# A change to a kernel

A Trainium2 kernel in raw Bass. Each change is traced through the code before it is run; then its result is given, and at the end why.

## The inputs

From the reference program:

~~~python
D_MODEL = 2048
BATCH = 1
SEQ = 256
DEPTH = 1
DEC_BATCH = 8
DEC_SEQ = 1
PAST_LEN = 2048
PAGE_SIZE = 128
POOL_WIDTH = D_MODEL // 2
POOL_WINDOWS = (2, 4, 8, 16)
N_POOL_GROUPS = len(POOL_WINDOWS)
POOL_GROUP = POOL_WIDTH // N_POOL_GROUPS
POOL_HIST = max(POOL_WINDOWS) - 1
CONV_WIDTH = D_MODEL // 2
CONV_K = 3
CONV_HIST = CONV_K - 1
D_FF = 4 * D_MODEL
IN_WIDTH = POOL_WIDTH + 3 * CONV_WIDTH + 2 * D_MODEL
N_ADA = 6
ALPHA = (2 * DEPTH) ** 0.25
BETA = (8 * DEPTH) ** -0.25
LN_EPS = 1e-5
kernel_name = "gated_pool_shortconv_deepnorm_adaln_step"
_drawn_inputs = setup_inputs
def setup_inputs(seed: int = 0) -> dict:
    key = jax.random.key(seed)
    ks = jax.random.split(key, 32)
    f32 = jnp.float32
    def nrm(k, shape, s):
        return jax.random.normal(k, shape, f32) * s
    d = {}
    d["x_prompt"] = nrm(ks[0], (BATCH, SEQ, D_MODEL), 1.0)
    d["x_sample"] = nrm(ks[1], (DEC_BATCH, DEC_SEQ, D_MODEL), 1.0)
    d["state_pool"] = nrm(ks[2], (DEPTH, DEC_BATCH, POOL_HIST, POOL_WIDTH), 1.0)
    d["state_conv"] = nrm(ks[3], (DEPTH, DEC_BATCH, CONV_HIST, CONV_WIDTH), 1.0)
    d["c_prompt"] = nrm(ks[4], (BATCH, D_MODEL), 1.0)
    d["c_sample"] = nrm(ks[5], (DEC_BATCH, D_MODEL), 1.0)
    d["w_ada"] = nrm(ks[6], (DEPTH, D_MODEL, N_ADA * D_MODEL), 0.3 * D_MODEL ** -0.5)
    d["b_ada"] = nrm(ks[7], (DEPTH, N_ADA * D_MODEL), 0.02)
    d["w_in"] = nrm(ks[8], (DEPTH, D_MODEL, IN_WIDTH), D_MODEL ** -0.5)
    d["pool_grp_w"] = nrm(ks[9], (DEPTH, N_POOL_GROUPS, POOL_GROUP, POOL_GROUP), POOL_GROUP ** -0.5)
    d["pool_scale"] = 1.0 + nrm(ks[10], (DEPTH, POOL_WIDTH), 0.1)
    d["conv_w"] = nrm(ks[11], (DEPTH, CONV_K, CONV_WIDTH), CONV_K ** -0.5)
    d["w_pool_up"] = nrm(ks[12], (DEPTH, POOL_WIDTH, D_MODEL), POOL_WIDTH ** -0.5)
    d["w_conv_up"] = nrm(ks[13], (DEPTH, CONV_WIDTH, D_MODEL), CONV_WIDTH ** -0.5)
    d["w_o"] = nrm(ks[14], (DEPTH, D_MODEL, D_MODEL), BETA * D_MODEL ** -0.5)
    d["ln1_g"] = 1.0 + nrm(ks[15], (DEPTH, D_MODEL), 0.05)
    d["ln1_b"] = nrm(ks[16], (DEPTH, D_MODEL), 0.02)
    d["w_ff1"] = nrm(ks[17], (DEPTH, D_MODEL, D_FF), D_MODEL ** -0.5)
    d["b_ff1"] = nrm(ks[18], (DEPTH, D_FF), 0.02)
    d["w_ff2"] = nrm(ks[19], (DEPTH, D_FF, D_MODEL), BETA * D_FF ** -0.5)
    d["b_ff2"] = nrm(ks[20], (DEPTH, D_MODEL), 0.02)
    d["ln2_g"] = 1.0 + nrm(ks[21], (DEPTH, D_MODEL), 0.05)
    d["ln2_b"] = nrm(ks[22], (DEPTH, D_MODEL), 0.02)
    return d
def setup_inputs(seed=0):
    import zlib
    import numpy as np
    out = dict(_drawn_inputs(seed))
    spreads = {}
    factors = {'pool_scale': 7.652, 'ln1_b': 2.88, 'b_ff1': 8.0, 'b_ff2': 8.0, 'ln2_b': 2.831}
    for name, (base, spread) in spreads.items():
        noise = np.random.default_rng([zlib.crc32(name.encode()), seed]).standard_normal(out[name].shape)
        drawn = base * np.exp(spread * noise) if base else spread * noise
        out[name] = __import__('jax').numpy.asarray(drawn.astype(out[name].dtype))
    for name, factor in factors.items():
        out[name] = (out[name] * factor).astype(out[name].dtype)
    return out
~~~

## The kernel

This version passes the check below. Parts that the changes do not touch are left out, as marked.

~~~python
from contextlib import ExitStack
import concourse.bass as bass
from concourse import mybir
F32 = mybir.dt.float32
F32R = mybir.dt.float32r
ALU = mybir.AluOpType
ACT = mybir.ActivationFunctionType
ds = bass.ds
P = 128
D = 2048
PROMPT = 256
NS = 8
TOK = PROMPT + NS
SEQS = 1 + NS
NT = D // P
# ... lines 16 to 23 left out
KC = 4
UC = 512
MT = UC // P
# ... lines 27 to 29 left out
BANKS = 4
AR = 2
ADA_UNITS = D // P // KC
GW = 512
PAIRS = 4
HU = 7
HW = 2 * UC
# ... lines 37 to 59 left out
X_FIRST = 2
V_PS, S_PS = 192, 336
SH1, SC1, GA1, SH2, SC2, GA2 = (NT * i for i in range(6))
SECTIONS = (GA1, SH2, SC2, GA2)
BLOCK = 32
C_AT = SEQS
GAP_ADA = 12
GAP_HELD = 5
GAP_FIRST, GAP_NEXT = 2, (5, 3, 2)
U2_ALL = KC + 3
LN_D = 3 + MT
C_ID, C_SEL = 0, 128
C_FIX = C_SEL + GROUP * SEQS
C_HIST = C_FIX + 64
C_ALL = C_HIST + 4 * NS
POOL_HI, POOL_LO, WIN, CONV_HI, MIX_LO = 0, 8, 16, 16, 24
Z, XC, BC, CC = 0, 8, 16, 24
MIX_HI, H_LO = 16, 16
V_AT = 32
def build_layer(nc, a, o):
    with ExitStack() as ctx:
        def sb(name, shape, dt=F32):
            return ctx.enter_context(nc.sbuf_tensor(name, shape, dt))
# ... lines 83 to 86 left out
        def sem(name):
            return ctx.enter_context(nc.semaphore(name))
# ... lines 89 to 96 left out
        Uf = sb("Uf", [P, 2 * NT, TOK])
        U = overlay("U", [P, 2 * NT, TOK], F32R, at_u)
# ... lines 99 to 102 left out
        PB = sb("PB", [P, 2 * NT, TOK])
        H = overlay("H", [P, 2 * NT, TOK], F32R, at_p)
# ... lines 105 to 108 left out
        ada = sb("ada", [P, 6 * NT, SEQS])
        at_c = here()
        c_t = sb("c_t", [P, NT, C_AT + 32])
        at_row = here()
        ada_row = sb("ada_row", [P, UC])
        cst = sb("cst", [P, C_ALL])
# ... lines 115 to 119 left out
        ident = cst[:, C_ID:C_ID + P]
# ... lines 121 to 131 left out
        first_ada = [[eight_tiles(PB, 8 * u) for u in range(ADA_UNITS)],
# ... lines 133 to 153 left out
        banks = ctx.enter_context(nc.psum_tensor("main", [P, BANKS, 512], F32))
        bank = [banks[:, i, :] for i in range(BANKS)]
        ps_ada = ctx.enter_context(nc.psum_tensor("ps_ada", [P, 512], F32))
        ps_adat = ctx.enter_context(nc.psum_tensor("ps_adat", [P, 512], F32))
        ps_a = ctx.enter_context(nc.psum_tensor("ps_a", [P, 512], F32))
        ps_b = ctx.enter_context(nc.psum_tensor("ps_b", [P, 512], F32))
        raw_landed = [sem(f"raw_landed{i}") for i in range(RAW)]
        ada_landed = [sem(f"ada_landed{i}") for i in range(AR)]
        quad_landed = [sem(f"quad_landed{i}") for i in range(AR)]
        first_landed = [sem(f"first_landed{i}") for i in range(2 * ADA_UNITS)]
        gap_landed = [sem(f"gap_landed{i}") for i in range(GAP_ADA)]
# ... lines 165 to 176 stand in the diff
        psum_free = sem("psum_free")
        ada_used = sem("ada_used")
        row_copied = sem("row_copied")
        adat_ready = sem("adat_ready")
        ada_ready = sem("ada_ready")
        section_ready = sem("section_ready")
        c_t_psum, c_t_ready = sem("c_t_psum"), sem("c_t_ready")
        vec_psum, vec_ready = sem("vec_psum"), sem("vec_ready")
        hist_psum, hist_copied, hist_ready = sem("hist_psum"), sem("hist_copied"), sem("hist_ready")
        more_vec_landed, more_x_landed = sem("more_vec_landed"), sem("more_x_landed")
        x_psum, x_ready = sem("x_psum"), sem("x_ready")
        zeroed = sem("zeroed")
        u_ready = sem("u_ready")
# ... lines 190 to 222 left out
        w_half = a["w_in"][0].rearrange("(h c p) n -> h p c n", c=2, p=P)
# ... lines 224 to 231 left out
        ps_scale = bank[2]
# ... lines 233 to 264 left out
        def _(sp):
            def load_main(s, n, src, size=US):
                sp.wait_ge(unit_split, slot_free(n))
                chunks = size // src.shape[-1]
                dst = raw[:, s, 0:size].rearrange("p (c n) -> p c n", c=chunks)
                sp.dma_start(dst, src).then_inc(raw_landed[s], 16)
            def load_ada(b, u, col):
                s = u % AR
                sp.wait_ge(ada_used, slot_free(ADA_UNITS * (b - 2) + u))
                sp.dma_start(ada_u[:, s], w_ada[u][:, :, ds(col, UC)]).then_inc(ada_landed[s], 16)
# ... lines 275 to 277 left out
            def load_quad(q, i, units):
                b, n0, spare = q * 4 + i, q * 16, 40 - q * 16
                for u in units:
                    if u < AR:
                        sp.wait_ge(ada_used, slot_free(ADA_UNITS * (b - 2) + u))
                        dst, landing = ada_raw[:, u, :], ada_landed[u]
                    else:
                        sp.wait_ge(part_done, done(n0 - 1))
                        sp.wait_ge(ada_used, slot_free(ADA_UNITS * (b - 2) + u - AR))
                        dst = quad_slot(spare, u - AR)
                        landing = quad_landed[u - AR]
                    if i < 2:
                        col = ((SH1, SC1)[i] + q * 4 + 4) * P
                        sp.dma_start(by_chunk(dst), w_ada[u][:, :, col:col + UC]).then_inc(landing, 16)
                    else:
                        k = (q - 1) * 8 + (i - 2) * 4 + u
                        sp.dma_start(dst, section_rows(k, GA1)).then_inc(landing, 16)
# ... lines 295 to 297 left out
            def load_section_pair(b, j, k0, section):
                for u in range(j + 1 - AR, j + 1):
                    s = u % AR
                    sp.wait_ge(ada_used, slot_free(ADA_UNITS * (b - 2) + u))
                    sp.dma_start(ada_raw[:, s, :], section_rows(k0 + u, section)).then_inc(ada_landed[s], 16)
            def load_first(b, u):
                for h, tile in enumerate((SH1, SC1)):
                    col = (tile + 2 * b) * P
                    sp.dma_start(first_ada[b][u][:, :, h * 2 * P:(h + 1) * 2 * P],
                                 w_ada[u][:, :, col:col + 2 * P]).then_inc(first_landed[ADA_UNITS * b + u], 16)
            def load_in(n):
                if n < 2 * HU:
                    load_main(n % RAW, n, w_half[n // HU][:, :, half_cols(n)])
                else:
                    load_main(n % RAW, n, w_in[0][:, :, n * UC:(n + 1) * UC])
            sp.dma_start(raw[0:SEQS - NS, 3, :], a["c_prompt"]).then_inc(c_landed, 16)
            sp.dma_start(raw[SEQS - NS:SEQS, 3, :], a["c_sample"]).then_inc(c_landed, 16)
            xp = a["x_prompt"][0].rearrange("(t p) n -> t p n", p=P)
            first = raw[:, 0, :].rearrange("p (c n) -> p c n", c=2)
            for h, tile, landing in ((1, SC1, scale_landed), (0, SH1, first_landed)):
# ... lines 318 to 324 stand in the diff
            load_in(1)
            load_in(2)
            sp.wait_ge(c_t_psum, 1)
            for u in range(ADA_UNITS - 1):
                load_first(1, u)
                load_in(3 + u)
            load_first(1, ADA_UNITS - 1)
            load_pair(2, 1, (SH1 + 4) * P)
            load_in(6)
            load_in(7)
            for t in range(2):
                sp.dma_start(x_rows[:, t, UC:D], xp[t][:, UC:D]).then_inc(rest_landed, 16)
# ... lines 337 to 376 left out
            def load_gap(k):
                if k in gap_after:
                    sp.wait_ge(ada_used, gap_used(gap_after[k]))
                elif k < 2:
                    sp.wait_ge(ada_used, gap_used(-1))
                elif k < GAP_HELD:
                    sp.wait_ge(part_done, done(U_WO - 1))
                else:
                    sp.wait_ge(part_done, done(U_FF - 1))
                sp.dma_start(gap_slot[k], section_rows(ADA_UNITS + k, GA2)).then_inc(gap_landed[k], 16)
# ... lines 387 to 424 left out
            for k, (t, c) in enumerate(y_part):
                cols = slice(c * UC, (c + 1) * UC)
# ... lines 427 to 432 left out
        def _(pool):
# ... lines 434 to 463 left out
            for g, s in enumerate(sums):
                two = slice(2 * g, 2 * g + 2)
# ... lines 466 to 469 left out
            for g, s in enumerate(sums):
                two = slice(2 * g, 2 * g + 2)
# ... lines 472 to 516 left out
            pool.wait_ge(ada_used, section_used(3))
# ... lines 518 to 524 left out
            pool.wait_ge(part_done, done(U_FF + 3 * 32 + 15))
# ... lines 526 to 528 left out
            for c in range(4):
                cols = slice(c * UC, (c + 1) * UC)
# ... lines 531 to 550 left out
        def _(act):
            def hi_part(s, nth, n, size=US):
                act.wait_ge(raw_landed[s], landed(nth))
                act.wait_ge(part_done, split_slot_free(n))
                nc.scalar.activation(w_hi[:, s % HL, 0:size], raw[:, s, 0:size], ACT.Copy).then_inc(hi_ready, 1)
            act.dma_start(cst[:, :], a["cst"]).then_inc(c_landed, 16)
            act.dma_start(x_sample, a["x_sample"][:, 0, :]).then_inc(x_landed, 16)
            xp = a["x_prompt"][0].rearrange("(t p) n -> t p n", p=P)
            for t in range(2):
                act.dma_start(x_rows[:, t, 0:X_FIRST * P], xp[t][:, 0:X_FIRST * P]).then_inc(x_landed, 16)
# ... lines 561 to 574 stand in the diff
            def copy_x(tiles):
                for t in tiles:
                    act.wait_ge(x_psum, t + 1)
                    src = bank[t][:, 0:PROMPT] if t < X_FIRST else x_bank[t % 2][:, 0:PROMPT]
                    if t in (X_FIRST, X_FIRST + 1):
                        src = ps_a[:, (t - X_FIRST) * PROMPT:(t - X_FIRST + 1) * PROMPT]
                    r = nc.scalar.copy(X[:, t, 0:PROMPT], src)
                    if t == 0:
                        r = copy_samples(slice(0, X_FIRST), bank[0][:, PROMPT:PROMPT + X_FIRST * NS])
                    if t == X_FIRST:
                        r = copy_samples(slice(X_FIRST, NT), ps_b[:, S_PS:S_PS + (NT - X_FIRST) * NS])
                    r.then_inc(x_ready, 1)
            def second_u():
                act.wait_ge(ada_ready, 2)
                for t in (2, 3):
                    nc.scalar.activation(Uf[:, KC + t, 0:PROMPT], X[:, t, 0:PROMPT], ACT.Identity,
                                         bias=ada[:, SH1 + t, 0:1], scale=ada[:, SC1 + t, 0:1])
# ... lines 592 to 628 stand in the diff
                hi_part((n + 1) % RAW, (n + 1) // RAW, n + 1)
                if n == 1:
                    copy_x(range(X_FIRST, KC))
                if n == 3:
                    act.wait_ge(hist_psum, 1)
                    nc.scalar.copy(vec[:, 0:P], ps_b[:, V_PS:V_PS + P])
                    nc.scalar.copy(vec[:, V_B2:V_ALL], ps_b[:, V_PS + P:V_PS + P + NT])
                    for g, w in enumerate(POOL_W):
                        nc.scalar.mul(hist_sum[:, 2 * g:2 * g + 2, :],
                                      ps_b[:, 2 * g * NS:2 * (g + 1) * NS].rearrange("p (t s) -> p t s", t=2), 1.0 / w)
# ... lines 639 to 646 stand in the diff
                    copy_x((2 * n - 12, 2 * n - 11))
                if n == 12:
                    copy_row(2, 3)
            with act.Fori(1, 3) as q:
                for i in range(4):
                    b = act.snap(q * 4 + i)
                    n0 = act.snap(q * 16 + i * 4)
                    for j in range(4):
                        if j == 3 and i == 1:
                            copy_row(q + 2, b)
                        hi_part((j + 1) % RAW, b + (j + 1) // 4, n0 + (j + 1))
            act.wait_ge(u_ready, 5)
# ... lines 659 to 681 left out
            def pooled_hi(h):
                act.wait_ge(yp_out, h + 1)
                t = 4 * h
                nc.scalar.copy(U[:, POOL_HI + t:POOL_HI + t + 4, :],
                               Uf[:, POOL_LO + t:POOL_LO + t + 4, :]).then_inc(yp_hi, 1)
# ... lines 687 to 689 left out
            def stage_state():
                act.wait_ge(state_psum, 1)
                nc.scalar.copy(zs[0:ALL_ROWS, 0:512], ps_a[0:ALL_ROWS, :]).then_inc(state_staged, 1)
                nc.scalar.copy(zs[0:ALL_ROWS, 512:1024], ps_b[0:ALL_ROWS, :]).then_inc(state_staged, 1)
# ... lines 694 to 721 left out
            def scale_y(t):
                nc.scalar.activation(X[:, t, 0:PROMPT], G[:, t, 0:PROMPT], ACT.Identity,
                                     scale=vec[:, V_G2 + t:V_G2 + t + 1]).then_inc(y_tiles, 1)
# ... lines 725 to 730 left out
            def std(l):
                if l:
# ... lines 733 to 735 left out
                    nc.scalar.activation(stat_t[g_part], off[g_part, 0:PROMPT], ACT.Identity,
                                         scale=stat_l[g_part]).then_inc(off_parts, 1)
# ... lines 738 to 746 left out
            def scale_u2(t):
                nc.scalar.activation(Uf[:, t + t // 4 * 4 + 4, 0:PROMPT], G[:, t, 0:PROMPT], ACT.Identity,
                                     bias=ada[:, SH2 + t, 0:1], scale=ada[:, SC2 + t, 0:1])
# ... lines 750 to 756 left out
            for k in range(2):
# ... lines 758 to 761 left out
                nc.scalar.copy(U[:, 8 + 2 * k:10 + 2 * k, :],
                               Uf[:, 12 + 2 * k:14 + 2 * k, :]).then_inc(u2_hi_ready, 1)
            for c in range(2, 4):
# ... lines 765 to 769 left out
                nc.scalar.copy(U[:, 8 * c:8 * c + 4, :], Uf[:, 8 * c + 4:8 * c + 8, :]).then_inc(u2_hi_ready, 1)
            def square(b, i):
# ... lines 772 to 775 left out
                nc.scalar.copy(H[:, 4 * i:4 * i + 4, :], r).then_inc(h_hi_ready, 1)
# ... lines 777 to 801 left out
            nc.scalar.activation(stat_t[b_part], rstd[b_part, 0:PROMPT], ACT.Identity,
                                 scale=stat_l[b_part]).then_inc(std_part, 1)
            act.wait_ge(col_ready, 1)
            for k in by_act:
                t, c = y_part[k]
                act.wait_ge(y_psum, k + 1)
                nc.scalar.activation(raw[:, t, c * UC:(c + 1) * UC], y_bank[k], ACT.Identity,
                                     scale=rcol[:, t:t + 1]).then_inc(y_by_act, 1)
                if k == 4:
                    act.wait_ge(ys_psum, 1)
                    nc.scalar.copy(raw[:, 2, 0:P], bank[0][:, 0:P]).then_inc(ys_copied, 1)
            t, c = y_part[by_act[-1]]
            act.wait_ge(y_by_act, len(by_act))
            act.dma_start(o["y_prompt"][0].rearrange("(t p) n -> t p n", p=P)[t][:, c * UC:(c + 1) * UC],
                          raw[:, t, c * UC:(c + 1) * UC]).then_inc(y_out, 16)
# ... lines 817 to 819 left out
        def _(dve):
            tt, ts, stt, cp = (nc.vector.tensor_tensor, nc.vector.tensor_scalar,
                               nc.vector.scalar_tensor_tensor, nc.vector.tensor_copy)
            def lo_part(s, n, size=US):
                dve.wait_ge(hi_ready, n + 1)
# ... lines 825 to 831 stand in the diff
                if len(tiles) == 2:
                    for k, tile in enumerate(tiles):
                        at = w - SEQS * (k + 1)
                        nc.vector.tensor_reduce(ada[:, ds(tile, MT), :], four[:, :, at:at + SEQS, :],
                                                mybir.AxisListType.X, ALU.add)
                    dve.drain()
                for k, tile in enumerate(tiles):
                    at = w - SEQS * (k + 1)
                    bias = vec[:, ds(tile + V_BADA, MT)].unsqueeze(2).to_broadcast([P, MT, SEQS])
                    part = ada[:, ds(tile, MT), :] if len(tiles) == 2 else src[:, :, at:at + SEQS]
                    r = tt(ada[:, ds(tile, MT), :], part, bias, ALU.add)
                r.then_inc(ada_ready, 1)
            def take_section(i):
                dve.wait_ge(ada_used, section_used(i))
# ... lines 846 to 848 left out
                bias = vec[:, tile + V_BADA:tile + V_BADA + NT].unsqueeze(2).to_broadcast([P, NT, SEQS])
                turned = ada_row[:, :].rearrange("p (t s) -> p t s", s=BLOCK)[:, :, 0:SEQS]
                tt(ada[:, tile:tile + NT, :], turned, bias, ALU.add).then_inc(section_ready, 1)
# ... lines 852 to 869 left out
            def split_u(q):
                hi4, lo4 = ds(q * 8, KC), ds(q * 8 + KC, KC)
                split(U[:, hi4, :], U[:, lo4, :], Uf[:, lo4, :]).then_inc(u_ready, 1)
# ... lines 873 to 876 left out
            cp(c_t[:, :, C_AT:C_AT + SEQS], ps_adat[:, 0:NT * SEQS].rearrange("p (t s) -> p t s", t=NT)).then_inc(c_t_ready, 1)
# ... lines 878 to 892 left out
            dve.wait_ge(vec_psum, 1)
            cp(vec[:, P:2 * P], ps_a[:, 0:P]).then_inc(vec_ready, 1)
# ... lines 895 to 899 left out
            def lo_piece(n, p):
                if n == 0 and p < 2:
                    dve.wait_ge(half_hi, p + 1)
                else:
                    dve.wait_ge(hi_ready, n + 1)
                if n < 2 * HU:
                    cols = slice(p * 2 * P, (p + 1) * 2 * P)
                    lo, r, hi = (w.rearrange("p (c n) -> p c n", c=2)[:, :, cols]
                                 for w in (w_lo[:, n % HL, :], raw[:, n % RAW, :], w_hi[:, n % HL, :]))
                else:
                    cols = slice(p * P, (p + 1) * P)
                    lo, r, hi = (w.rearrange("p (c n) -> p c n", c=KC)[:, :, cols]
                                 for w in (w_lo[:, n % HL, :], raw[:, n % RAW, :], w_hi[:, n % HL, :]))
# ... lines 913 to 922 stand in the diff
            def shift_samples(t):
# ... lines 924 to 954 stand in the diff
                   ALU.subtract).then_inc(u_ready, 1)
            dve.wait_ge(x_ready, X_FIRST)
            take_first_scale()
            take_first_shift()
            lo_piece(0, 0)
            lo_first_u(0).then_inc(u_tile, 1)
            lo_first_u(1).then_inc(u_ready, 1)
# ... lines 962 to 969 stand in the diff
                    src = banks[:, p % 2 * 2:p % 2 * 2 + 2, 0:TOK]
                    dve.wait_ge(part_done, done(n, p))
                    if n < HU:
                        cp(dst, src).then_inc(psum_free, 1)
                    else:
                        tt(dst, src, dst, ALU.add).then_inc(psum_free, 1)
                    if p == 0:
# ... lines 977 to 982 stand in the diff
                v, y = PB[:, CC:CC + PT, :], PB[:, XC:XC + PT, :]
                if at == 3:
                    dve.wait_ge(hist_ready, 1)
                    dve.drain().then_inc(z_ready, 1)
                if at == 8:
# ... lines 988 to 990 left out
                if at == 9:
# ... lines 992 to 1011 left out
                if at == 14:
                    dve.drain()
                    tt(H[:, XC:XC + PT, :], y, U[:, CONV_HI:CONV_HI + PT, :].bitcast(F32),
                       ALU.subtract).then_inc(yc_ready, 1)
            def in_block(q, i, steady=True):
                for j in range(4):
                    last = not steady and i == 3 and j == 3
                    lo_part((j + 1) % RAW, q * 16 + 4 * i + j + 1, GW if last else US)
                    for m in range(MT):
                        t = 16 * i + 4 * j + m
                        dst = PB[:, t, :] if t < 32 else G[:, t - 32, :]
                        dve.wait_ge(part_done, done(q * 16 + 4 * i + j, m))
                        tt(dst, bank[m][:, 0:TOK], dst, ALU.add).then_inc(psum_free, 1)
# ... lines 1025 to 1037 left out
            def first_tiles(n, tiles):
                for m in tiles:
                    dve.wait_ge(part_done, done(n, m))
                    cp(G[:, 4 * n + m - 32, :], bank[m][:, 0:TOK]).then_inc(psum_free, 1)
# ... lines 1042 to 1073 left out
            def up_piece(p):
                dve.wait_ge(hi_ready, U_UP + 1)
                lo, r, hi = (w.rearrange("p (c n) -> p c n", c=KC)[:, :, p * P:(p + 1) * P]
# ... lines 1077 to 1093 left out
            def up_block(n, first=False):
# ... lines 1095 to 1107 left out
                lo = Mf[:, ds(n * 4, MT), :]
# ... lines 1109 to 1225 left out
            def lo_u2(c, t, n):
                dve.wait_ge(u2_hi_ready, c)
                hi = t + t // KC * KC
# ... lines 1229 to 1264 left out
            def ff_quarter(q, first=False, last=False):
                for i in range(4):
                    for j in range(4):
                        if j == 2:
                            for m in range(MT):
                                t = 4 * i + m
                                dve.wait_ge(part_done, done(q * 32 + U_FF + 4 * i + 3, m))
                                bias = vec[:, ds(q * 16 + V_BFF1 + t, 1)]
# ... lines 1273 to 1317 left out
            nc.vector.reciprocal(rcol[:, :], ps_ada[:, 0:2]).then_inc(col_ready, 1)
            dve.drain()
            for k in by_dve:
                t, c = y_part[k]
                dve.wait_ge(y_psum, k + 1)
                ts(raw[:, t, c * UC:(c + 1) * UC], y_bank[k], rcol[:, t:t + 1], None, ALU.mult).then_inc(y_by_dve, 1)
        @block.tensor
        def _(pe):
            mm = nc.tensor.matmul
            def three(out, w, x_hi, x_lo, start, stop):
                wh, wl = w
                mm(out, wh, x_hi, start=start, stop=False)
                mm(out, wh, x_lo, start=False, stop=False)
                return mm(out, wl, x_hi, start=False, stop=stop)
            def w_of(s, c, m, width=UC):
                cols = slice(c * width + m * P, c * width + (m + 1) * P)
                return w_hi[:, s, cols], w_lo[:, s, cols]
            def tile_of(tensor, t):
                return tensor[:, ds(t, 1), :].rearrange("p a n -> p (a n)")
            def unit(j, n, t0, hi, lo, first=True, last=True, early=None, pieces=None):
                if not pieces:
                    pe.wait_ge(unit_split, split_done(n))
                for m in range(MT):
# ... lines 1341 to 1349 left out
                    r.then_inc(part_done, 1)
            def four_chunks(u, w, at=C_AT, first=True, last=True):
                for j in range(KC):
                    r = mm(ps_ada[32 * j:32 * j + 32, :], c_t[:, KC * u + j, ds(at, 32)], w[:, j, :],
                           start=first and u == 0, stop=last and u == ADA_UNITS - 1)
                return r
            def hist_sums(tiles):
                for t in tiles:
                    g = C_HIST + NS * (t // 2)
                    mm(ps_b[:, NS * t:NS * (t + 1)], hist[0:NS * HIST, t * P:(t + 1) * P],
                       cst[0:NS * HIST, g:g + NS], start=True, stop=True)
            def hist_turn(tiles):
                for t in tiles:
                    c0 = PT * NS + NS * CH * t
                    r = nc.tensor.transpose(ps_b[:, c0:c0 + NS * CH], hist[0:NS * CH, (PT + t) * P:(PT + t + 1) * P],
                                            ident[0:NS * CH, 0:NS * CH])
                r.then_inc(hist_psum, 1)
            def first_half_unit(u, h):
                if h:
# ... lines 1369 to 1415 stand in the diff
                    if n == 2:
                        hist_sums((2 * p, 2 * p + 1))
            def section_unit(i, k, w):
                blocks = w.rearrange("p (t j s) -> p j t s", j=KC, s=BLOCK)
                for j in range(KC):
                    r = mm(section_bank[i][BLOCK * j:BLOCK * j + BLOCK, :], c_t[:, k, C_AT:C_AT + BLOCK], blocks[:, j],
                           start=k == 0, stop=k == NT - 1)
                r.then_inc(ada_used, 1)
            def landed_pairs(b):
                early = isinstance(b, int) and b < A_QUAD
                return (b - 2) * 2 - (0 if early else A_LAST - A_QUAD)
            def ada_quad(q, i, units):
                b = q * 4 + i
                for u in units:
# ... lines 1430 to 1432 left out
                    else:
                        pe.wait_ge(quad_landed[u - AR], (b - A_QUAD + 1) * 16)
                        w = quad_slot(40 - q * 16, u - AR)
                    if i < 2:
                        if u == 0 and i == 0:
                            pe.wait_ge(row_copied, q + 2)
                        four_chunks(u, by_chunk(w), SEQS * i, i == 0, i == 1).then_inc(ada_used, 1)
# ... lines 1440 to 1444 left out
            def section_pair(b, j, i, k0):
                if j % AR == 0:
                    for u in range(j, j + AR):
                        pe.wait_ge(ada_landed[u % AR], (landed_pairs(b) + u // AR + 1) * 16)
                        section_unit(i, k0 + u, ada_raw[:, u % AR, :])
            def ada_unit(b, u, g, at, first, last):
                pe.wait_ge(ada_landed[u % AR], (landed_pairs(b) + u // AR + 1) * 16)
                if u == 0 and first:
                    pe.wait_ge(row_copied, g)
                four_chunks(u, ada_u[:, u % AR], at, first, last).then_inc(ada_used, 1)
            def ada_pair(b, j, g, at, first, last):
# ... lines 1456 to 1472 stand in the diff
            for t in range(NT):
                r = nc.tensor.transpose(ps_adat[:, SEQS * t:SEQS * (t + 1)], raw[0:SEQS, 3, t * P:(t + 1) * P],
                                        ident[0:SEQS, 0:SEQS])
            r.then_inc(c_t_psum, 1)
            pe.wait_ge(c_t_ready, 1)
            def turn_x(tiles):
                for t in tiles:
                    if t >= KC + 2:
                        pe.wait_ge(x_ready, t - 1)
                    b = bank[t] if t < X_FIRST else x_bank[t % 2]
                    if t in (X_FIRST, X_FIRST + 1):
                        b = ps_a[:, (t - X_FIRST) * PROMPT:(t - X_FIRST + 1) * PROMPT]
                    for k in range(2):
                        r = nc.tensor.transpose(b[:, k * P:(k + 1) * P], x_rows[:, k, t * P:(t + 1) * P], ident)
                    r.then_inc(x_psum, 1)
            def warm(count):
                for k in range(count):
                    nc.tensor.transpose(bank[3][:, 0:P], ident, ident)
            def turn_samples(tiles, dst):
                for t in tiles:
                    c0 = NS * (t - tiles[0])
                    nc.tensor.transpose(dst[:, c0:c0 + NS], x_sample[:, t * P:(t + 1) * P], ident[0:NS, 0:NS])
            first_half_unit(0, 1)
            first_half_unit(1, 1)
            pe.wait_ge(x_landed, 3 * 16)
            turn_samples(range(X_FIRST), bank[0][:, PROMPT:TOK + NS])
            turn_x(range(X_FIRST))
            pe.wait_ge(vec_landed, len(VECTORS) * 16)
            nc.tensor.transpose(ps_a[:, 0:P], ada_row[:, 0:P], ident).then_inc(vec_psum, 1)
# ... lines 1502 to 1521 stand in the diff
                if n == 3:
                    pe.wait_ge(more_vec_landed, len(MORE_VECTORS) * 16)
                    nc.tensor.transpose(ps_b[:, V_PS:V_PS + P], more_vec[:, 0, 0:P], ident)
                    nc.tensor.transpose(ps_b[:, V_PS + P:V_PS + P + NT], more_vec[0:NT, 1, 0:P], ident[0:NT, 0:NT])
                    hist_turn(range(PT))
                    second_unit(0)
                    second_unit(1)
# ... lines 1529 to 1541 stand in the diff
                    pe.wait_ge(x_ready, KC)
                    pe.wait_ge(hist_copied, 1)
                if HU <= n < HU + 6:
                    turn_x((2 * n - 10, 2 * n - 9))
            n = 2 * HU
            for m in range(MT):
                pe.wait_ge(lo_pieces, PAIRS * n + m + 1)
                if m % 2 == 0:
                    pe.wait_ge(psum_free, pair_free(PAIRS * n + m // 2))
                for c in range(KC):
                    r = three(bank[m][:, 0:TOK], w_of(n % HL, c, m), U[:, c, :], U[:, KC + c, :], c == 0, c == KC - 1)
                r.then_inc(part_done, 1)
# ... lines 1554 to 1556 left out
            def quads(q, i, j):
                units = range(ADA_UNITS) if j == 3 else ()
                if q == 1 and i == 0:
                    units = {0: range(AR), 3: range(AR, ADA_UNITS)}.get(j, ())
                ada_quad(q, i, units)
            for q in (1, 2):
                for i in range(4):
                    for j in range(4):
                        quads(q, i, j)
# ... lines 1566 to 1572 stand in the diff
                for j in range(4):
                    section_pair(i + A_LAST, j, 1, i * 4)
                    in_unit(3, i, j)
            pe.wait_ge(pooled_ready, 1)
            for g in range(4):
                pe.wait_ge(unit_split, split_done(U_GRP + g))
                for m in range(2):
# ... lines 1580 to 1585 left out
                    r.then_inc(part_done, MT // 2)
            pe.wait_ge(cols_gathered, 1)
            pe.wait_ge(section_ready, 1)
            for t in range(PT):
                b, cols = (ps_a, ps_b)[t // 4], slice(t % 4 * P, t % 4 * P + P)
                r = nc.tensor.transpose(b[0:ALL_ROWS, cols], last_cols[:, t, :], ident)
            r.then_inc(state_psum, 1)
            def up_block(n, with_ada=True):
                for j in range(4):
# ... lines 1595 to 1597 left out
                    hi, lo = (((U, POOL_HI + k), (U, POOL_LO + k)), ((U, CONV_HI + k), (H, XC + k)))[j // 2]
# ... lines 1599 to 1604 left out
            pe.wait_ge(ada_ready, 5)
# ... lines 1606 to 1608 left out
            def pe_early_mean(l):
                pe.wait_ge(ln_in, 2 * l + 1)
                mm(ps_a[:, 0:TOK], ones, early_sum, start=True, stop=True).then_inc(ln_mean, 1)
# ... lines 1612 to 1650 left out
            at = gap_ada(0, GAP_FIRST)
# ... lines 1652 to 1674 left out
            at = gap_ada(at, GAP_NEXT[0])
# ... lines 1676 to 1757 left out
~~~

## The check

Each version is built for the chip and then run in the instruction-level simulator with its race detector on. The run must end, and the outputs must be finite and agree with the reference within bounds. A version can fail by a data race, a semaphore race, a deadlock, NaN or inf, wrong values, a read of memory that it has not written, or a refusal by the build. The simulator fills memory that was never written with NaN and refuses most reads of bytes that still belong to an earlier tile. The race detector takes semaphore waits and drains, with what follows from them, as order. Queue order serves between TensorE's matmuls and transposes, except in the row-tile case below; on another engine it does not order a compute instruction's write after an earlier compute instruction's read, whatever the distance. It also counts as data races, when nothing orders them, two engines on one PSUM bank and 32-partition quadrant, reads included; two matmuls from different row tiles of one tiling mode into one bank and quadrant; and two Pool instructions in which different Q7 cores both read or both write the same 16 partitions, the cores being counted from each operand's start partition. A wait on an engine's compute instruction covers its earlier compute instructions. Most reads of SBUF or PSUM bytes last written under another tensor's name are refused, padding included.

## Change 1, to the kernel above

~~~diff
--- before.py
+++ after.py
@@ -165,12 +165,11 @@
         c_landed, x_landed, rest_landed, vec_landed, hist_landed = (
             sem("c_landed"), sem("x_landed"), sem("rest_landed"), sem("vec_landed"), sem("hist_landed"))
         hi_ready = sem("hi_ready")
-        half_landed, half_hi, lo_pieces = sem("half_landed"), sem("half_hi"), sem("lo_pieces")
+        half_landed = [sem(f"half_landed{p}") for p in range(2)]
+        half_hi, lo_pieces = sem("half_hi"), sem("lo_pieces")
         u_samples, u_hi_ready = sem("u_samples"), sem("u_hi_ready")
         scale_landed = [sem(f"scale_landed{i}") for i in range(ADA_UNITS)]
-        scale_rows, scale_copied, scale_turned = sem("scale_rows"), sem("scale_copied"), sem("scale_turned")
-        scale_ready, u_scaled, u_shifted, u_tile = (
-            sem("scale_ready"), sem("u_scaled"), sem("u_shifted"), sem("u_tile"))
+        scale_rows, scale_ready, u_tile = sem("scale_rows"), sem("scale_ready"), sem("u_tile")
         unit_split = sem("unit_split")
         first_rows = sem("first_rows")
         part_done = sem("part_done")
@@ -318,7 +317,9 @@
                 for u in range(ADA_UNITS):
                     sp.dma_start(first_ada[0][u][:, :, h * 2 * P:(h + 1) * 2 * P],
                                  w_ada[u][:, :, tile * P:(tile + 2) * P]).then_inc(landing[u], 16)
-            sp.dma_start(first[:, :, 0:UC], w_half[0][:, :, 0:UC]).then_inc(half_landed, 16)
+            for p in range(2):
+                cols = slice(p * 2 * P, (p + 1) * 2 * P)
+                sp.dma_start(first[:, :, cols], w_half[0][:, :, cols]).then_inc(half_landed[p], 16)
             for t in range(2):
                 sp.dma_start(x_rows[:, t, X_FIRST * P:UC], xp[t][:, X_FIRST * P:UC]).then_inc(more_x_landed, 16)
             sp.dma_start(first[:, :, UC:HW], w_half[0][:, :, UC:HW]).then_inc(raw_landed[0], 16)
@@ -561,14 +562,11 @@
             for at, n, name in VECTORS:
                 act.dma_start(ada_row[at % P:at % P + n, 0:P], vector_rows(name)).then_inc(vec_landed, 16)
             def copy_row(g, b):
-                if isinstance(b, int) and b < 2:
-                    act.wait_ge(first_rows, b + 1)
+                act.wait_ge(ada_used, (b - 1) * ADA_UNITS + AR)
+                if isinstance(g, int):
+                    act.wait_ge(ada_ready, g)
                 else:
-                    act.wait_ge(ada_used, (b - 1) * ADA_UNITS + AR)
-                if isinstance(b, int) and b == 0:
-                    act.wait_ge(vec_psum, 1)
-                else:
-                    act.wait_ge(adat_ready, g)
+                    act.wait_ge(adat_ready, g - 2)
                 nc.scalar.copy(ada_row[:, :], ps_ada[:, :]).then_inc(row_copied, 1)
             def copy_samples(tiles, src):
                 return nc.scalar.copy(X[:, tiles, PROMPT:TOK], src.rearrange("p (t s) -> p t s", s=NS))
@@ -592,37 +590,30 @@
                 act.drain()
                 act.wait_ge(u_samples, 2)
                 nc.scalar.copy(U[:, 2:4, :], Uf[:, KC + 2:KC + 4, :]).then_inc(u_hi_ready, 1)
-            def copy_scale_row():
-                act.wait_ge(scale_rows, 1)
-                act.wait_ge(vec_psum, 1)
-                nc.scalar.copy(ada_row[:, 2 * P:UC], ps_scale[:, 2 * P:UC]).then_inc(scale_copied, 1)
             def scale_first_u():
                 act.wait_ge(scale_ready, 1)
                 for t in range(2):
                     nc.scalar.activation(Uf[:, KC + t, 0:PROMPT], X[:, t, 0:PROMPT], ACT.Identity,
-                                         scale=ada[:, SC1 + t, 0:1]).then_inc(u_scaled, 1)
-            def copy_shift_row():
-                act.wait_ge(first_rows, 1)
-                nc.scalar.copy(ada_row[:, 0:2 * P], ps_ada[:, 0:2 * P]).then_inc(row_copied, 1)
+                                         scale=ada[:, SC1 + t, 0:1])
+                act.drain()
             def first_hi(p):
+                act.wait_ge(half_landed[p], 16)
                 hi, r = (w[:, 0, :].rearrange("p (c n) -> p c n", c=2)[:, :, p * 2 * P:(p + 1) * 2 * P]
                          for w in (w_hi, raw))
                 nc.scalar.activation(hi, r, ACT.Copy).then_inc(half_hi, 1)
             def first_u(t):
-                act.wait_ge(u_shifted, t + 1)
-                nc.scalar.copy(U[:, t, :], Uf[:, KC + t, :]).then_inc(u_hi_ready, 1)
+                act.wait_ge(ada_ready, 1)
+                nc.scalar.activation(U[:, t, 0:PROMPT], Uf[:, KC + t, 0:PROMPT], ACT.Identity,
+                                     bias=ada[:, SH1 + t, 0:1]).then_inc(u_hi_ready, 1)
             def half_of(w, h):
                 return w[:, 0, :].rearrange("p (c n) -> p c n", c=2)[:, :, h * UC:(h + 1) * UC]
             copy_x(range(X_FIRST))
-            copy_scale_row()
             scale_first_u()
-            copy_shift_row()
-            act.wait_ge(half_landed, 16)
             act.wait_ge(part_done, split_slot_free(0))
             first_hi(0)
             first_u(0)
+            first_u(1)
             first_hi(1)
-            first_u(1)
             act.wait_ge(raw_landed[0], landed(0))
             nc.scalar.activation(half_of(w_hi, 1), half_of(raw, 1), ACT.Copy).then_inc(hi_ready, 1)
             for n in range(N_IN):
@@ -639,8 +630,6 @@
                     nc.scalar.copy(hist_conv[:, :, :].rearrange("p t (k s) -> p t k s", k=CH),
                                    ps_b[:, PT * NS:PT * NS * 3].rearrange("p (t s k) -> p t k s", t=PT, k=CH)
                                    ).then_inc(hist_copied, 1)
-                if n == 5:
-                    copy_row(1, 1)
                 if n == 6:
                     second_u()
                 if 8 <= n < 14:
@@ -825,7 +814,7 @@
                 tt(w_lo[:, s % HL, 0:size], raw[:, s, 0:size], w_hi[:, s % HL, 0:size].bitcast(F32),
                    ALU.subtract).then_inc(unit_split, 1)
             def take_ada(g, *tiles):
-                dve.wait_ge(adat_ready, g + 1)
+                dve.wait_ge(adat_ready, g - 1)
                 w = len(tiles) * SEQS
                 src = ps_adat[:, 0:MT * w].rearrange("p (t s) -> p t s", t=MT)
                 four = ps_adat[:, :].rearrange("p (t g s) -> p t s g", t=MT, g=KC)
@@ -913,10 +902,13 @@
                 tt(lo, r, hi.bitcast(F32), ALU.subtract).then_inc(lo_pieces, 1)
                 if p == PAIRS - 1:
                     dve.drain().then_inc(unit_split, 1)
-            two = ps_adat[:, 0:MT * SEQS].rearrange("p (t s) -> p t s", t=MT)
-            def take_two(tile, k):
+            def turn_first(bank, at, blocks):
+                cols = slice(at * BLOCK, (at + blocks) * BLOCK)
+                return nc.vector.transpose(ada_row[:, cols], bank[:, 0:blocks * BLOCK])
+            def take_two(tile, at):
                 bias = vec[:, V_BADA + tile:V_BADA + tile + 2].unsqueeze(2).to_broadcast([P, 2, SEQS])
-                return tt(ada[:, tile:tile + 2, :], two[:, 2 * k:2 * k + 2, :], bias, ALU.add)
+                turned = ada_row[:, at * BLOCK:(at + 2) * BLOCK].rearrange("p (t s) -> p t s", s=BLOCK)
+                return tt(ada[:, tile:tile + 2, :], turned[:, :, 0:SEQS], bias, ALU.add)
             def scale_samples(t):
                 return tt(Uf[:, KC + t:KC + t + 2, PROMPT:TOK], X[:, t:t + 2, PROMPT:TOK],
                           ada[:, SC1 + t:SC1 + t + 2, 1:SEQS], ALU.mult)
@@ -924,31 +916,39 @@
                 s2 = Uf[:, KC + t:KC + t + 2, PROMPT:TOK]
                 return tt(s2, s2, ada[:, SH1 + t:SH1 + t + 2, 1:SEQS], ALU.add)
             def take_second():
-                dve.wait_ge(adat_ready, 2)
-                take_two(SH1 + 2, 0)
-                take_two(SC1 + 2, 1).then_inc(ada_ready, 1)
+                dve.wait_ge(first_rows, 2)
+                turn_first(ps_ada, 8, 4).then_inc(row_copied, 1)
+                dve.drain()
+                take_two(SH1 + 2, 8)
+                take_two(SC1 + 2, 10).then_inc(ada_ready, 1)
                 dve.drain()
                 dve.wait_ge(x_ready, 2 * X_FIRST)
                 scale_samples(2)
                 dve.drain()
                 shift_samples(2).then_inc(u_samples, 1)
             def take_first_scale():
-                dve.wait_ge(scale_turned, 1)
-                take_two(SC1, 1).then_inc(scale_ready, 1)
+                dve.wait_ge(scale_rows, 1)
+                turn_first(ps_scale, 4, 2)
+                dve.drain()
+                take_two(SC1, 4).then_inc(scale_ready, 1)
                 dve.drain()
                 scale_samples(0)
             def take_first_shift():
-                dve.wait_ge(adat_ready, 1)
-                take_two(SH1, 0).then_inc(ada_ready, 1)
-                dve.drain()
-                shift_samples(0).then_inc(u_samples, 1)
-                for t in range(2):
-                    dve.wait_ge(u_scaled, t + 1)
-                    u = Uf[:, KC + t, 0:PROMPT]
-                    ts(u, u, ada[:, SH1 + t, 0:1], None, ALU.add).then_inc(u_shifted, 1)
+                dve.wait_ge(first_rows, 1)
+                turn_first(ps_ada, 6, 2).then_inc(row_copied, 1)
+                dve.drain()
+                take_two(SH1, 6).then_inc(ada_ready, 1)
+                dve.drain()
+                shift_samples(0)
+                dve.drain()
+                hi, lo = U[:, 0:2, PROMPT:TOK], slice(KC, KC + 2)
+                cp(hi, Uf[:, lo, PROMPT:TOK]).then_inc(u_samples, 1)
+                dve.drain()
+                tt(U[:, lo, PROMPT:TOK], Uf[:, lo, PROMPT:TOK], hi.bitcast(F32), ALU.subtract)
             def lo_first_u(t):
                 dve.wait_ge(u_hi_ready, t + 1)
-                return tt(U[:, KC + t, :], Uf[:, KC + t, :], U[:, t, :].bitcast(F32), ALU.subtract)
+                return stt(U[:, KC + t, 0:PROMPT], Uf[:, KC + t, 0:PROMPT], ada[:, SH1 + t, 0:1],
+                           U[:, t, 0:PROMPT].bitcast(F32), ALU.add, ALU.subtract)
             def lo_second_u():
                 dve.wait_ge(u_hi_ready, 3)
                 tt(U[:, KC + 2:KC + 4, :], Uf[:, KC + 2:KC + 4, :], U[:, 2:4, :].bitcast(F32),
@@ -962,8 +962,6 @@
             lo_piece(0, 1)
             lo_piece(0, 2)
             def half_block(n):
-                if n == HU - 1:
-                    take_second()
                 for p in range(PAIRS):
                     t = n % HU * 8 + 2 * p
                     dst = PB[:, t:t + 2, :] if t < 32 else G[:, t - 32:t - 30, :]
@@ -977,6 +975,8 @@
                         lo_piece(n, PAIRS - 1)
                     else:
                         lo_piece(n + 1, p - 1)
+                    if n == HU - 2 and p == 1:
+                        take_second()
                     if n == HU - 1 and p == 1:
                         lo_second_u()
             def conv_step(at):
@@ -1369,47 +1369,57 @@
                     pe.wait_ge(scale_landed[u], 16)
                 else:
                     pe.wait_ge(first_landed[u], 16)
-                cols = slice(h * 2 * P, (h + 1) * 2 * P)
+                out = ps_scale if h else ps_ada
                 for j in range(KC):
-                    out = ps_scale if h else ps_ada
-                    r = mm(out[32 * j:32 * j + 32, cols], c_t[:, KC * u + j, C_AT:C_AT + 32],
-                           first_ada[0][u][:, j, cols], start=u == 0, stop=u == ADA_UNITS - 1)
+                    blocks = first_ada[0][u][:, j, h * 2 * P:(h + 1) * 2 * P].rearrange("p (t q s) -> p q t s",
+                                                                                       q=KC, s=BLOCK)
+                    for q in range(KC):
+                        r = mm(out[BLOCK * q:BLOCK * q + BLOCK, 0:2 * BLOCK], c_t[:, KC * u + j, C_AT:C_AT + BLOCK],
+                               blocks[:, q], start=u == 0 and j == 0, stop=u == ADA_UNITS - 1 and j == KC - 1)
                 if u == ADA_UNITS - 1:
                     r.then_inc(scale_rows if h else first_rows, 1)
-            def first_turn(h):
-                if h:
-                    pe.wait_ge(scale_copied, 1)
-                else:
-                    pe.wait_ge(row_copied, 1)
-                for m in (2 * h, 2 * h + 1):
-                    r = mm(ps_adat[:, SEQS * m:SEQS * (m + 1)], ada_row[:, m * P:(m + 1) * P],
-                           cst[:, C_SEL:C_SEL + SEQS], start=True, stop=True)
-                r.then_inc(scale_turned if h else adat_ready, 1)
             def second_unit(u):
                 if u == 0:
                     pe.wait_ge(row_copied, 1)
                 pe.wait_ge(first_landed[ADA_UNITS + u], 2 * 16)
-                r = four_chunks(u, first_ada[1][u])
+                for j in range(KC):
+                    blocks = first_ada[1][u][:, j].rearrange("p (t q s) -> p q t s", q=KC, s=BLOCK)
+                    for q in range(KC):
+                        r = mm(ps_ada[BLOCK * q:BLOCK * q + BLOCK, 0:4 * BLOCK], c_t[:, KC * u + j, C_AT:C_AT + BLOCK],
+                               blocks[:, q], start=u == 0 and j == 0, stop=u == ADA_UNITS - 1 and j == KC - 1)
                 if u == ADA_UNITS - 1:
                     r.then_inc(first_rows, 1)
                 elif u < AR:
                     r.then_inc(ada_used, 1)
+            def first_pair():
+                w = [w_of(0, c, e, HW) for e in range(2) for c in range(2)]
+                acc = [bank[e][:, 0:TOK] for e in range(2)]
+                pe.wait_ge(u_samples, 1)
+                pe.wait_ge(u_hi_ready, 1)
+                pe.wait_ge(half_hi, 1)
+                for e in range(2):
+                    mm(acc[e], w[2 * e][0], U[:, 0, :], start=True, stop=False)
+                pe.wait_ge(lo_pieces, 1)
+                for e in range(2):
+                    mm(acc[e], w[2 * e][1], U[:, 0, :], start=False, stop=False)
+                pe.wait_ge(u_tile, 1)
+                for e in range(2):
+                    mm(acc[e], w[2 * e][0], U[:, KC, :], start=False, stop=False)
+                pe.wait_ge(u_ready, 1)
+                for e in range(2):
+                    r = three(acc[e], w[2 * e + 1], U[:, 1, :], U[:, KC + 1, :], False, True)
+                r.then_inc(part_done, 1)
             def half_unit(n):
                 h = n // HU
                 if n == 0:
-                    pe.wait_ge(u_tile, 1)
+                    first_pair()
                 else:
                     pe.wait_ge(u_ready, h + 1)
-                for p in range(PAIRS):
+                for p in range(1 if n == 0 else 0, PAIRS):
                     pe.wait_ge(lo_pieces, PAIRS * n + p + 1)
                     if PAIRS * n + p >= 2:
                         pe.wait_ge(psum_free, pair_free(PAIRS * n + p))
-                    order = [(e, c) for e in range(2) for c in range(2)]
-                    if n == 0 and p == 0:
-                        order = [(e, c) for c in range(2) for e in range(2)]
-                    for k, (e, c) in enumerate(order):
-                        if n == 0 and p == 0 and k == 2:
-                            pe.wait_ge(u_ready, 1)
+                    for e, c in ((e, c) for e in range(2) for c in range(2)):
                         r = three(bank[p % 2 * 2 + e][:, 0:TOK], w_of(n % HL, c, 2 * p + e, HW), U[:, 2 * h + c, :],
                                   U[:, KC + 2 * h + c, :], c == 0, c == 1)
                     r.then_inc(part_done, 1)
@@ -1456,17 +1466,12 @@
                 if j % AR == 0:
                     for u in range(j, j + AR):
                         ada_unit(b, u, g, at, first, last)
-            def ada_turn(g, blocks=1):
+            def ada_turn(g):
                 pe.wait_ge(row_copied, g + 1)
-                if not (isinstance(g, int) and g == 0):
-                    pe.wait_ge(ada_ready, g)
-                w = blocks * SEQS
+                pe.wait_ge(ada_ready, g)
                 for m in range(MT):
                     row = ada_row[:, m * P:(m + 1) * P]
-                    if blocks == 2:
-                        r = nc.tensor.transpose(ps_adat[:, m * P:(m + 1) * P], row, ident)
-                    else:
-                        r = mm(ps_adat[:, w * m:w * (m + 1)], row, cst[:, C_SEL:C_SEL + w], start=True, stop=True)
+                    r = nc.tensor.transpose(ps_adat[:, m * P:(m + 1) * P], row, ident)
                 r.then_inc(adat_ready, 1)
             pe.sem_inc(part_done, HL * MT)
             pe.wait_ge(c_landed, 3 * 16)
@@ -1502,20 +1507,18 @@
             first_half_unit(2, 1)
             first_half_unit(3, 1)
             first_half_unit(0, 0)
-            first_turn(1)
+            turn_samples(range(X_FIRST, NT), ps_b[:, S_PS:512])
             first_half_unit(1, 0)
             warm(6)
             first_half_unit(2, 0)
             warm(6)
             first_half_unit(3, 0)
-            warm(5)
-            first_turn(0)
-            pe.wait_ge(more_x_landed, 2 * 16)
-            pe.wait_ge(vec_ready, 1)
-            turn_samples(range(X_FIRST, NT), ps_b[:, S_PS:512])
-            turn_x(range(X_FIRST, KC))
-            warm(2)
+            warm(8)
             for n in range(2 * HU):
+                if n == 1:
+                    pe.wait_ge(more_x_landed, 2 * 16)
+                    pe.wait_ge(vec_ready, 1)
+                    turn_x(range(X_FIRST, KC))
                 if n == 2:
                     pe.wait_ge(x_ready, KC)
                     pe.wait_ge(hist_landed, 2 * 16)
@@ -1529,13 +1532,11 @@
                 if n == 5:
                     second_unit(2)
                     second_unit(3)
-                if n == HU - 1:
-                    ada_turn(1)
                 if n >= HU - 1 and n % 2 == 0:
                     b, j = divmod(n - HU + 1, 4)
                     ada_pair(b + 2, j, 2, SEQS * b, b == 0, b == 1)
                 if n == 2 * HU - 1:
-                    ada_turn(2, 2)
+                    ada_turn(2)
                 half_unit(n)
                 if n == HU:
                     pe.wait_ge(rest_landed, 2 * 16)
@@ -1566,7 +1567,7 @@
                         pe.wait_ge(u_ready, q + 2)
                         in_unit(q, i, j)
                     if i == 1:
-                        ada_turn(q + 2, 2)
+                        ada_turn(q + 2)
             pe.wait_ge(u_ready, 5)
             pe.wait_ge(row_copied, 5)
             for i in range(4):
~~~

### Trace

1. The diff in order.
 - Semaphores: `half_landed` becomes a list of two; `scale_copied`, `scale_turned`, `u_scaled`, `u_shifted` go.
 - SP: the half-unit load into raw slot 0 becomes two DMAs of 256 columns per chunk.
 - ACT: `copy_row` waits change; `copy_scale_row`, `copy_shift_row`, `copy_row(1, 1)` go; `scale_first_u` drains; `first_u` adds the shift while writing `U`.
 - DVE: `take_ada` waits on `g - 1`; `turn_first` transposes `ps_scale`/`ps_ada` into `ada_row`; samples are split on DVE; `lo_first_u` becomes `stt`; `take_second` moves to n = HU-2 = 5.
 - PE: first and second ada units write 32-row blocks; `first_turn` goes; `first_pair` is new; `turn_samples`/`turn_x` move; `ada_turn(1)` goes.

2. Split load. DMA p fills `cols` p*256 to p*256+255 of both chunks and raises `half_landed[p]` to 16. `first_hi(p)` waits `half_landed[p]` at 16 and reads exactly those columns. `lo_piece(0, p)` for p = 0, 1 waits `half_hi` p+1 and reads piece p. Each transfer has its own semaphore, so the Trainium skill's warning (DMA page) about two transfers sharing one does not apply.

3. Block arithmetic. `blocks` for h splits 256 columns as t=2, q=4, s=32; `blocks[:, q]` gives 64 moving columns, the output `0:2 * BLOCK` is 64. Row 32q+j, column 32t+s holds sequence j against weight column 128t+32q+s. A 32x32 block transpose puts it at partition 32q+s, column 32t+j, which is feature 128t+(32q+s) of sequence j. `take_two` reads `[:, :, 0:SEQS]`. The second pass has t=4: SH1+2, SH1+3, SC1+2, SC1+3, matching `take_two(SH1 + 2, 8)` and `(SC1 + 2, 10)`.

4. Accumulation. `start=u == 0 and j == 0` is given once for each q, to a different quadrant. The Trainium skill (PSUM page) says the clear covers the bank on the quadrants written, so q=1 leaves q=0 alone. Sixteen matmuls accumulate per quadrant, and no sum over `C_SEL` is needed. All have K=128, so no second row tile arises. Each 128-partition read finds all four quadrants written.

5. Does the turn overwrite the vectors still in `ada_row[:, 0:P]`? Scale uses columns 128 to 191, shift 192 to 255, second 256 to 383. None meets 0 to 127, and none meets another, so no DVE write follows a read of the same bytes. `copy_row(2, 3)` later writes all 512, after `ada_ready` 2, which the second `take_two` raises. DVE had waited `vec_psum` by then, so the PE read is also behind it. Each turn is followed by a drain before `take_two`.

6. PSUM hazards on the turned banks. `ps_scale` is `bank[2]`; PE next writes bank 2 at pair 1 of unit 0, after `lo_pieces` 2. That increment follows `take_first_scale` on DVE, and a wait covers earlier instructions. `ps_ada`: second_unit(0) waits `row_copied` 1, raised by the shift turn. At n=6 `ada_pair` with g=2 waits `row_copied` 2, raised by the turn in `take_second`. Warm writes bank 3 only.

7. Counts. `row_copied`: DVE 1, 2, then ACT 3 at n=12. Could ACT's increment arrive early and satisfy a wait for 2? ACT waits `ada_ready` 2, raised after DVE's second `row_copied`; ordered. `ada_used` there must be 10: 2 from second units, 8 from b=2, 3. `ada_turn(2)` needs `row_copied` 3 and `ada_ready` 2 and makes `adat_ready` 1; `take_ada(2)` waits 1. In the loop q=1: `copy_row(3, 5)` waits `adat_ready` 1 and `ada_used` 18; `ada_turn(3)` needs `row_copied` 4, `ada_ready` 3. For q=2 everything rises by one. `g` is dynamic there, so `isinstance(g, int)` selects the right branch.

8. First tiles of U. ACT writes scaled `Uf[KC+t, 0:PROMPT]`, drains, then waits `ada_ready` 1 and writes `U[:, t, 0:PROMPT]` with the bias. DVE computes (Uf + shift) - hi in place in the overlaid lo tile after `u_hi_ready` t+1; that wait covers the ACT read. Is the shift now missing from a stored `Uf`? The lo tile overwrites those same bytes, so only hi and lo survive. The operands of `stt` start at one partition and include one `[P, 1]` scalar, legal on DVE.

9. Samples. Scale, a drain in the next function, shift, drain, `cp` to hi, drain, `tt` to lo. `cp` raises `u_samples` to 1; the lo samples precede `lo_first_u(0)` on DVE, whose `u_tile` covers them. `take_second` raises it to 2, which second_u awaits.

10. `first_pair`. Weight list order is e outer, c inner, so `w[2*e]` is chunk 0. Hi weights of both e lie in columns 0 to 255, covered by `half_hi` 1; lo by `lo_pieces` 1. `U[:, 0, :]` is covered by `u_hi_ready` 1 for prompt and `u_samples` 1 for samples; `U[:, KC]` by `u_tile`; chunk 1 by `u_ready` 1. Banks 0 and 1 held x transposes; `u_hi_ready` 1 follows `copy_x` on ACT. Each bank gets one start, and `part_done` rises once, as the removed pair did.

11. Moved transposes. `turn_samples` writes `ps_b` columns 336 to 447 from `x_sample`, landed by `x_landed` 48; `ps_b` has no earlier printed user. ACT reads it after `x_psum` 3. `turn_x` for tiles 2, 3 at n=1 waits `more_x_landed` 32 and `vec_ready`, so DVE has left `ps_a`. At n=2 PE waits `x_ready` 4 before `hist_sums` writes `ps_b`.

12. Deadlock. DVE at half_block(5), p=1 has done `lo_piece(6, 0)`, then waits `first_rows` 2, issued by PE before half_unit(5). `x_ready` 4 comes from ACT's n=1 trip, whose `x_psum` comes from PE at n=1 ahead of half_unit(1); that needs only unit 0. PE at n=6 waits `row_copied` 2, which DVE reaches from half_unit(5). ACT's second_u at n=6 then receives `ada_ready` 2 and `u_samples` 2; DVE's `lo_second_u` at half_block(6) gets `u_hi_ready` 3. At the start, ACT's first_u needs `ada_ready` 1, which DVE gives without waiting for ACT beyond `x_ready` 2. No cycle.

13. Weighing. Removed names could survive only in omitted lines, which nothing printed suggests. The riskiest new access is PE's reuse of `bank[2]` after DVE's direct read, closed by `pe.wait_ge(lo_pieces, PAIRS * n + p + 1)`. The forecast is that the check passes.

Verdict before the run: it passes the check (chance of passing: 84 in 100).

### Result

The version failed with a data race.

~~~text
PsumBankConflict: PSUM bank conflict (core 0): Activation READ(ps_a) and the earlier PE WRITE(ps_a) both use PSUM bank 6, partitions 0-31, and nothing orders them: the earlier instruction is PE instruction #237 and engine Activation is only synchronized with PE instructions through #235.
Prior Instruction I-4657 :  PE Matmult out=[dt.float32@ps_a_set+384:[[512, 128], [1, 128]]] in=[dt.float32@cst_set:[[251, 128], [1, 128]], dt.float32@Uf_set+4544:[[8448, 128], [1, 128]]] start_tensor_calc=True stop_tensor_calc=True is_transpose=True tile_size=(128, 128) tile_position=(0, 0)  update:S[x_psum]++1
Current Instruction I-940 : ACT TensorCopy wait:S[x_psum]>=3 out=[dt.float32@X_set+528:[[4224, 128], [1, 256]]] in=[dt.float32@ps_a_set:[[512, 128], [1, 256]]] 
~~~

## Trying a fix

The message sets ACT's read of `ps_a`, released by `x_psum` 3, against PE instruction #237, the tile 3 transpose that raises `x_psum` to 4. Tiles 2 and 3 lie in the two halves of `ps_a`, one bank. `copy_x` waits `t + 1`, so at tile 2 ACT is ordered only through #235 and can read the bank while PE writes tile 3. Before the change `turn_x(range(X_FIRST, KC))` stood ahead of unit 0, and the `part_done` wait in `hi_part(2)` likely covered both tiles. Moving it under `if n == 1:` put it after unit 0 and took that cover away. ACT must wait for both tiles before reading either. Waiting in `copy_x` keeps the moved transposes; tiles 0 and 1 have separate banks, and later tiles alternate between the two `x_bank` entries.

~~~diff
--- before.py
+++ after.py
@@ -573,5 +573,5 @@
             def copy_x(tiles):
                 for t in tiles:
-                    act.wait_ge(x_psum, t + 1)
+                    act.wait_ge(x_psum, KC if X_FIRST <= t < KC else t + 1)
                     src = bank[t][:, 0:PROMPT] if t < X_FIRST else x_bank[t % 2][:, 0:PROMPT]
                     if t in (X_FIRST, X_FIRST + 1):
~~~

With `KC` equal to 4, tile 2 and tile 3 are both read after the last transpose into `ps_a`, and the sample read of `ps_b` follows the same wait. PE issues both tiles together before `half_unit(1)` and waits for neither copy between them, so no cycle appears. PE reaches `ps_b` again only after `x_ready` 4. No count changes. The remaining risk is a second fault in the new turns or in `first_pair`, which this one hid. Chance of passing: 83 in 100.

The patched version passed the check.

The run confirms that a wait for both tiles closes the conflict, and the check found no second fault behind it; the patched version was not run on a chip. The patch cures the fault. It gives up the overlap of the tile 2 copy with the tile 3 transposes, which the shared bank forbids. That the wait in `hi_part` covered both tiles before rests on left-out lines, as the try's "likely" says. The try's "ACT must wait for both tiles before reading either" is too strict: a wait by PE for `x_ready` 3 before it transposes tile 3 would also order the copy of tile 2 and those transposes.

## Why change 1 failed

The check decides the case: two engines on one PSUM bank and quadrant conflict, reads included. The Trainium skill's PSUM page says the same of the chip: colliding reads mostly return wrong data, even in disjoint columns. The copy of tile 2 can come out wrong there if the two overlap in time. The earlier protection was incidental: a wait meant for a weight slot, likely behind unit 0.

The trace in hindsight. Step 11 reached the moved lines and stopped short. It said, rightly, of tiles 2 and 3 that PE waits "`more_x_landed` 32 and `vec_ready`, so DVE has left `ps_a`". That settles the previous user of the bank. It leaves out the next one, ACT. Step 12 used the same copy only to look for a cycle.

The printed code was enough. Asking which PE writes to `ps_a` follow the third increment of `x_psum` gives tile 3's two transposes at once. Asking what the move to n == 1 took away points to the `part_done` wait in `hi_part`.

Step 13 then ranked the reuse of `bank[2]` as riskiest, although `lo_pieces` closes it. Step 7's "For q=2 everything rises by one" is also false of `ada_used`: with b = 9 its threshold goes from 18 to 34, which played no part in the failure.

To carry over. When work on a PSUM bank is moved, check that any two accesses by different engines to one 32-partition quadrant of that bank are still ordered, whichever columns they touch. The order may come from a wait of the reader that covers the other pieces, or from a wait of the writer for the reader. Ask also which wait gave that order at the old position.
